# A change to a kernel

A Trainium2 kernel in raw Bass. Each change is traced through the code before it is run; then its result is given, and at the end why.

## The inputs

From the reference program:

~~~python
D_MODEL = 1024
BATCH = 1
SEQ = 256
DEPTH = 2
HEAD_DIM = 64
LRU_WIDTH = D_MODEL // 2
LRU_BLOCKS = LRU_WIDTH // HEAD_DIM
SB_HEADS = D_MODEL // 256
FOX_HEADS = D_MODEL // 256
SB_WIDTH = SB_HEADS * HEAD_DIM
FOX_WIDTH = FOX_HEADS * HEAD_DIM
D_MIX = LRU_WIDTH + SB_WIDTH + FOX_WIDTH
CONV_WIDTH = 4
LRU_C = 8.0
D_FF = 2816
Q_BLOCK = 128
N_SUB = 3
EPS = 1e-6
SPLIT_SIZES = (LRU_WIDTH, LRU_WIDTH,
               SB_WIDTH, SB_WIDTH, SB_WIDTH,
               FOX_WIDTH, FOX_WIDTH, FOX_WIDTH,
               FOX_HEADS)
N_IN = sum(SPLIT_SIZES)
SPLIT_POINTS = tuple(int(v) for v in np.cumsum(SPLIT_SIZES)[:-1])
CHUNK = 64
NEG_INF = -1e30
N_MIXERS = 4
GROUP_W = D_MODEL // N_MIXERS
D_MIX_2 = N_MIXERS * GROUP_W
POOL_WINDOWS = (2, 4, 8, 16)
N_POOL_GROUPS = len(POOL_WINDOWS)
POOL_GROUP = GROUP_W // N_POOL_GROUPS
CA_HEADS = GROUP_W // HEAD_DIM
CA_LEFT_CHUNKS = 8
CA_MAX_REL = 256
CA_REL_SIZE = CHUNK + CA_MAX_REL
SA_HEADS = GROUP_W // HEAD_DIM
def setup_inputs(seed=0):
    out = dict(first_inputs(seed))
    for name, value in second_inputs(seed + 1).items():
        if name != "x":
            out[name + "_2"] = value
    return out
def setup_inputs(seed=0):
    import zlib
    import numpy as np
    out = dict(_drawn_inputs(seed))
    spreads = {}
    factors = {'b_rgate': 8.0,
     'b_igate': 8.0,
     'g_mix_2': 3.311,
     'pool_scale_2': 4.66,
     'ca_rel_2': 2.877,
     'mla_g_cq_2': 8.0,
     'mla_g_ckv_2': 7.61,
     'g_group_2': 4.321,
     'g_ffn_2': 4.576}
    for name, (base, spread) in spreads.items():
        noise = np.random.default_rng([zlib.crc32(name.encode()), seed]).standard_normal(out[name].shape)
        drawn = base * np.exp(spread * noise) if base else spread * noise
        out[name] = jnp.asarray(drawn.astype(out[name].dtype))
    for name, factor in factors.items():
        out[name] = (out[name] * factor).astype(out[name].dtype)
    return out
~~~

## The kernel

This version passes the check below. Parts that the changes do not touch are left out, as marked.

~~~python
from contextlib import ExitStack
import numpy as np
import concourse.bass as bass
from concourse import mybir
F32 = mybir.dt.float32
F32R = mybir.dt.float32r
ALU = mybir.AluOpType
ACT = mybir.ActivationFunctionType
AX = mybir.AxisListType
D = 1024
S = 256
KD = 8
# ... lines 13 to 40 left out
SUBS = [("ffn", 0, 0), ("mix1", 0, 1), ("ffn", 0, 2), ("ffn", 1, 0), ("mix1", 1, 1), ("ffn", 1, 2),
        ("mix2", 0, 0), ("ffn", 0, 1), ("mix2", 1, 0), ("ffn", 1, 1)]
NSUB = len(SUBS)
NTICK = {"ffn": 33, "mix1": 14, "mix2": 14}
# ... lines 45 to 61 left out
ROUNDS = {"mix1": ((0, 1, 2, 3), (6, 7, 4, 5)), "mix2": ((6, 7, 0, 1), (4, 5, 2, 3))}
OTILES = {"mix2": ((6, 0), (0, 0), (6, 1), (0, 1), (4, 0), (4, 1), (2, 0), (2, 1))}
BRANCH_AT = (6, 4)
OUT0 = {6: 0, 8: 8}
SHARE_AT = {"mix1": (21, 21, 21, 23), "mix2": (21, 22, 23, 23)}
# ... lines 67 to 72 left out
def build(nc, A):
    ctx = ExitStack()
    with ctx:
# ... lines 76 to 89 left out
        SQ = sb("SQ", [128, KD, S])
# ... lines 91 to 110 left out
        s_hi, s_lo, s_half = sem("s_hi"), sem("s_lo"), sem("s_half")
# ... lines 112 to 133 left out
        s_z, s_zl, s_zs, s_zh, s_zr, s_cum, s_ze, s_spv, s_fsel = (sem("s_" + k) for k in (
            "z", "zl", "zs", "zh", "zr", "cum", "ze", "spv", "fsel"))
# ... lines 136 to 141 left out
        s_op2, s_xp = sem("s_op2"), sem("s_xp")
        s_pn, s_inv = sem("s_pn"), sem("s_inv")
        s_bsq, s_badd, s_bss, s_br, s_by, s_bh, s_bl = (sem("s_" + k) for k in ("bsq", "badd", "bss", "br", "by", "bh", "bl"))
# ... lines 145 to 155 left out
        def v3(ap, a):
            return ap.rearrange("p (a s) -> p a s", a=a)
# ... lines 158 to 160 left out
        for n, (kind, l, j) in enumerate(SUBS):
            UNIT0.append(len(units))
            if kind == "mix1":
                units += [(A[f"win{l}"][i], HALF) for i in range(8)] + [(A[f"winv{l}"][i], HALF) for i in range(2)]
                units += [(A[f"wout{l}"][i], HALF) for i in range(4)]
            elif kind == "mix2":
# ... lines 167 to 192 left out
        def half_of(i):
            n = units[i // 2][1]
            if NSPLIT <= i < BEGIN:
                return WHX[:, i - NSPLIT, 0:n], WLX[:, i - NSPLIT, 0:n]
            if BEGIN <= i < EXTRA:
                return WX[:, 2 * (i - BEGIN), 0:n], WX[:, 2 * (i - BEGIN) + 1, 0:n]
            return WH[:, i % NSPLIT, 0:n], WL[:, i % NSPLIT, 0:n]
# ... lines 200 to 220 left out
        SBV = v3(scr(512), 2)
        FXV = v3(scr(512), 2)
# ... lines 223 to 246 left out
        YH = nc.alloc_sbuf_tensor_at("YH", [128, KD, S], F32R, offset=scr_at)
        YL = nc.alloc_sbuf_tensor_at("YL", [128, KD, S], F32R, offset=scr_at + 4 * KD * S)
# ... lines 249 to 293 left out
        def modulated(i, j):
            if i < FIRST_ADA:
                return s_mod0, FIRST_MODS.index(("ada", i, j)) + 1
# ... lines 297 to 318 left out
        def summed(n, c):
            last = depth_of(n) * (c + 1) - 1
            if last % 8 == 7:
                return s_half, down_half(n) + last // 8 + 1
# ... lines 323 to 325 left out
        def summed2(n, r, c):
            k, k0 = (len(ROUNDS[SUBS[n][0]][i]) for i in (r, 0))
            last = (k0 * KD if r else 0) + k * c + k - 1
            if last % 8 == 7:
                return s_half, down_half(n) + last // 8 + 1
            return s_op2, 8 * MIX_AT[n] + 4 * r + c // 2 + 1
        def out_banks(n, r):
            return (((0, 1, 2, 3), (4, 5, 0, 1)) if SUBS[n][0] == "mix1" else ((0, 1), (2, 3, 0, 1)))[r]
        def out_bank2(n, r, c):
            banks = out_banks(n, r)
            return PS[:, banks[c % len(banks)], 0:256]
# ... lines 337 to 342 left out
        def gains_of(n):
            return f"gmix{SUBS[n][1]}" if SUBS[n][0] == "mix1" else f"ggroup{SUBS[n][1]}"
# ... lines 345 to 353 left out
        def _(e):
# ... lines 355 to 360 left out
            for p, (kind, i, j) in enumerate(loads):
                if p == 1:
                    e.dma_start(x_rows, A["x"].rearrange("(t p) d -> p t d", p=128)).then_inc(s_xload, 16)
                if p >= NSLOT:
                    was, o, side = loads[p - NSLOT]
                    if was == "half":
                        e.wait_ge(s_lo, o + 1)
# ... lines 368 to 387 left out
        def _(e):
# ... lines 389 to 467 left out
            for n, (kind, l, _) in enumerate(SUBS):
# ... lines 469 to 472 left out
                if kind == "mix1":
# ... lines 474 to 476 left out
                    for t in range(2):
                        e.wait_ge(s_inv, 2 * l + t + 1)
                        inverse = stat[t][:, 12:16].rearrange("p (h o) -> p h o", o=1).to_broadcast([128, 4, 128 * (t + 1)])
                        e.tensor_tensor(softmax_of(t), softmax_of(t), inverse, ALU.mult).then_inc(s_pn, 1)
# ... lines 481 to 502 left out
        def _(e):
            def mm(out, lhsT, rhs, start=True, stop=True, skip=False):
                return e.matmul(out, lhsT, rhs, start=start, stop=stop, skip_group_check=skip)
            def narrow(out, moving):
                mm(out[0:4, :], WF[:, 0, 0:4], moving)
            def cols(i, n, out, first, paced=False):
                wh, wl = (v3(w, KD) for w in half_of(i))
                e.wait_ge(s_hi, i + 1)
# ... lines 511 to 513 left out
                if first:
                    e.wait_ge(s_lo, i + 1)
                    for k in range(KD):
                        e.wait_ge(s_hh, 8 * n + k + 1)
                        mm(out, wh[:, k, :], HH[:, k, 0:S], start=k == 0, stop=False)
                        mm(out, wl[:, k, :], HH[:, k, 0:S], start=False, stop=False)
                    for k in range(KD):
                        e.wait_ge(s_hl, 8 * n + k + 1)
                        last = mm(out, wh[:, k, :], HL[:, k, 0:S], start=False, stop=k == KD - 1)
                else:
                    for k in range(KD):
                        mm(out, wh[:, k, :], HH[:, k, 0:S], start=k == 0, stop=False)
                        mm(out, wh[:, k, :], HL[:, k, 0:S], start=False, stop=False)
                    e.wait_ge(s_lo, i + 1)
                    for k in range(KD):
                        last = mm(out, wl[:, k, :], HH[:, k, 0:S], start=False, stop=k == KD - 1)
                last.then_inc(s_half, 1)
            def begun(h):
                return PS[:, up_bank(h // 2), 256 * (h % 2):256 * (h % 2) + 256]
            def first_pair(k, h):
                wh, wl = (v3(w, KD) for w in half_of(h))
                if k == 0:
                    e.wait_ge(s_lo, h + 1)
                    if h % 2 == 0:
                        e.wait_ge(s_x0, h // 2 + 1)
                mm(begun(h), wh[:, k, :], HH[:, k, 0:S], start=k == 0 and h % 2 == 0, stop=False, skip=True)
                mm(begun(h), wl[:, k, :], HH[:, k, 0:S], start=False, stop=False, skip=True)
            def first_rest(k, h):
                wh = v3(half_of(h)[0], KD)
                return mm(begun(h), wh[:, k, :], HL[:, k, 0:S], start=False, stop=k == KD - 1, skip=True)
# ... lines 544 to 553 left out
            def first_paced(k):
                e.wait_ge(s_xn, 2)
                e.wait_ge(s_hh, k + 1)
                e.wait_ge(s_lo, 1)
                mm(PS[0:4, 4, 0:256], half_of(0)[0][:, 0:4], HH[:, k, 0:S])
            def first_products():
# ... lines 560 to 576 left out
                for halves in ((0, 1, 2, 3), (4, 5, 6, 7)):
                    first_pairs((7,), halves)
                    e.wait_ge(s_hl, 8)
                    for h in halves:
                        first_rest(7, h).then_inc(s_half, 1)
# ... lines 582 to 586 left out
            def early(n, p, b):
                i = 2 * UNIT0[n] + p
                wh, wl = (v3(w, KD) for w in half_of(i))
# ... lines 590 to 592 left out
                e.wait_ge(s_hi, i + 1)
                if p == 3:
                    e.wait_ge(s_lo, i + 1)
                    for k in range(KD):
                        mm(out, wh[:, k, :], HH[:, k, 0:S + 2], start=k == 0, stop=False)
                        mm(out, wh[:, k, :], HL[:, k, 0:S + 2], start=False, stop=False)
                        mm(out, wl[:, k, :], HH[:, k, 0:S + 2], start=False, stop=k == KD - 1).then_inc(s_free if k < KD - 1 else s_half, 1)
                    return
                last_chunk = KD - 1 if p == 0 else KD
                for k in range(last_chunk):
                    if p == 0:
                        e.wait_ge(s_yl, 8 * (n - 1) + k + 1)
                    mm(out, wh[:, k, :], HH[:, k, 0:S + 2], start=k == 0, stop=False)
                    if p == 1 and k == 6 and SUBS[n - 1][0] != "ffn":
                        sum_squares(n)
                    mm(out, wh[:, k, :], HL[:, k, 0:S + 2], start=False, stop=False)
                e.wait_ge(s_lo, i + 1)
                for k in range(last_chunk):
                    last = mm(out, wl[:, k, :], HH[:, k, 0:S + 2], start=False, stop=k == KD - 1)
                if p == 0:
# ... lines 613 to 616 left out
                    mm(out, wh[:, k, :], HH[:, k, 0:S + 2], start=False, stop=False)
                    mm(out, wh[:, k, :], HL[:, k, 0:S + 2], start=False, stop=False)
                    last = mm(out, wl[:, k, :], HH[:, k, 0:S + 2], start=False, stop=True)
                last.then_inc(s_half, 1)
            def early_pair(n):
                h = 2 * UNIT0[n]
                outs = [PS[:, 2 + p, 0:S + 2] for p in range(2)]
                whs, wls = ([v3(half_of(h + p)[i], KD) for p in range(2)] for i in range(2))
                e.wait_ge(s_x, 8 * n - 3)
                for p in range(2):
                    e.wait_ge(s_hi, h + p + 1)
# ... lines 628 to 637 left out
                for p in range(2):
                    e.wait_ge(s_lo, h + p + 1)
                    for k in range(KD):
                        last = mm(outs[p], wls[p][:, k, :], HH[:, k, 0:S + 2], start=False, stop=k == KD - 1)
                    last.then_inc(s_half, 1)
            def columns(n, u, b, freed, between=None):
                if freed:
                    e.wait_ge(s_proj, PROJ0[n] + freed)
                cols(2 * UNIT0[n] + 2 * u, n, PS[:, b, 0:256], u == 2, u == 2)
                if between:
                    between()
                cols(2 * UNIT0[n] + 2 * u + 1, n, PS[:, b, 256:512], False)
            def tokens(n, u, b, freed, between):
                e.wait_ge(s_proj, PROJ0[n] + freed)
                for i in range(2):
                    h = 2 * UNIT0[n] + 2 * u + i
                    wh, wl = (v3(w, 4) for w in half_of(h))
                    e.wait_ge(s_hi, h + 1)
                    for t in range(2):
                        out, q = PS[:, b, 256 * t:256 * t + 256], slice(128 * t, 128 * t + 128)
                        for k in range(4):
                            mm(out, HH[:, 4 * i + k, q], wh[:, k, :], start=i == 0 and t == 0 and k == 0, stop=False, skip=True)
                            mm(out, HL[:, 4 * i + k, q], wh[:, k, :], start=False, stop=False, skip=True)
                    e.wait_ge(s_lo, h + 1)
                    for t in range(2):
                        out, q = PS[:, b, 256 * t:256 * t + 256], slice(128 * t, 128 * t + 128)
                        for k in range(4):
                            last = mm(out, HH[:, 4 * i + k, q], wl[:, k, :], start=False, stop=i == 1 and k == 3, skip=True)
                    last.then_inc(s_half, 1)
                    if i == 0:
                        between()
            def turned_out(n, o):
                e.wait_ge(s_od, o + 1)
                if tile_ahead(n, o) >= 0:
                    e.wait_ge(s_ol, tile_ahead(n, o) + 1)
# ... lines 673 to 678 stand in the diff
                for c in range(KD):
                    out = out_bank2(n, r, c)
                    if r == 0 and c >= len(out_banks(n, 0)):
                        e.wait_ge(s_xp, m8 + c + 1 - len(out_banks(n, 0)))
                    if r == 1 and c in (2, 3):
                        e.wait_ge(s_xp, m8 + c + 5)
                    if r == 1 and c >= 4:
# ... lines 686 to 691 stand in the diff
                        wh, wl = (v3(w, KD) for w in half_of(h))
                        if i % 8 == 0:
# ... lines 694 to 701 stand in the diff
                        mm(out, wh[:, i % 8, :], YL[:, k, :], start=False, stop=False)
                        if i % 8 == 0:
                            e.wait_ge(s_lo, h + 1)
                        last = mm(out, wl[:, i % 8, :], YH[:, k, :], start=False, stop=j == len(ks) - 1)
                        if i % 8 == 7:
                            last.then_inc(s_half, 1)
                        elif j == len(ks) - 1:
                            last.then_inc(s_op2, 1)
                    for step in between.get(c, ()):
                        step()
            def turned_back(c):
                e.wait_ge(*((s_xg, c + 1) if c < KD - 1 else (s_xgl, 1)))
                for t in range(2):
                    last = e.transpose(PS[:, (6 if c < 4 else 0) + t, 128 * (c % 4):128 * (c % 4) + 128], XG[:, c, 128 * t:128 * t + 128], ident1)
                if c % 4 == 3:
                    last.then_inc(s_xt, 1)
            def token_sums(c):
                for t in range(2):
                    last = mm(PS[:, 2, t:t + 1], SQ[:, c, 128 * t:128 * t + 128], one, start=c < KD - 1 and t == 0,
                              stop=c == KD - 1, skip=True)
                return last
            def out_proj(n, xh, xl, ready):
                kt = depth_of(n)
                h0 = down_half(n)
                for i in range(KD * kt):
                    c, k, g = i // kt, i % kt, i % 8
                    h = h0 + i // 8
                    wh, wl = (v3(w, KD) for w in half_of(h))
                    if g == 0:
                        e.wait_ge(s_hi, h + 1)
                    if k == 0 and chunk_ahead(n, c) >= 0:
                        e.wait_ge(s_x, 8 * n + chunk_ahead(n, c) + 1)
# ... lines 734 to 736 left out
                    mm(out, wh[:, g, :], xh(k), start=k == 0, stop=False)
                    mm(out, wh[:, g, :], xl(k), start=False, stop=False)
                    if g == 0:
                        e.wait_ge(s_lo, h + 1)
                    last = mm(out, wl[:, g, :], xh(k), start=False, stop=k == kt - 1)
                    if g == 7:
                        last.then_inc(s_half, 1)
                    elif k == kt - 1:
# ... lines 745 to 755 left out
            def ffn(n):
                j = FFN_AT[n]
                paced = (4, 5, 7) if n == 0 else (2, 3) if SUBS[n - 1][0] == "mix1" else (2,)
                if n == 0:
                    first_products()
                for f in range(BEGIN // 2 if n == 0 else 0, NF):
                    if f >= 5:
                        e.wait_ge(s_glu, NF * j + f - 4)
                    for part in range(2):
                        if n > 0 and f == 0 and SUBS[n - 1][0] == "mix1":
                            if part == 0:
                                early_pair(n)
                        elif n > 0 and f < 2:
# ... lines 769 to 773 left out
            def mixer1(n):
# ... lines 775 to 785 left out
                def forget(ks):
                    e.wait_ge(s_wfh, l + 1)
                    for k in ks:
                        mm(PS[0:36, 6, 0:256], WF[:, l, 4 * k:4 * k + 36], HH[:, k, 0:S], start=k == 0, stop=k == KD - 1, skip=True)
                        last = mm(PS[0:4, 6, 0:256], WF[:, l, 4 * k:4 * k + 4], HL[:, k, 0:S], start=False, stop=k == KD - 1, skip=True)
                    if KD - 1 in ks:
# ... lines 792 to 823 left out
                def fox_values():
# ... lines 825 to 827 left out
                    for p in range(2):
                        last = by_channels(0, p, lambda kt, h: FXV[:, kt, 64 * h:64 * h + 64],
# ... lines 830 to 832 left out
                def branch_squares(i):
                    e.wait_ge(s_badd, 2 * l + i + 1)
                    mm(branch_sums(i), ones, squares[:, 0, :]).then_inc(s_bss, 1)
# ... lines 836 to 856 left out
                def stick_values():
# ... lines 858 to 860 left out
                    for p in range(2):
                        last = by_channels(1, p, lambda kt, h: SBV[:, kt, 64 * h:64 * h + 64],
# ... lines 863 to 865 left out
                    e.wait_ge(s_apt, r0 + 2)
                    e.wait_ge(s_gnsum, l + 1)
                    mm(PS[:, 7, 0:256], ones, GT[:, 0, :]).then_inc(s_gnss, 1)
                def beside_sbv():
                    fox_turn(0, 0)
                    fox_turn(1, 0)
                    stick_scores(1)
                    fox_turn(1, 1)
                    recurrence_sums()
                for p in range(4):
                    early(n, p, 2 + p)
                columns(n, 2, 0, 0)
                columns(n, 3, 1, 0, lambda: (gate(0), gate(1), forget(range(4))))
                columns(n, 4, 0, 3, lambda: (gate(2), gate(3), forget(range(4, KD))))
                columns(n, 5, 1, 4)
                columns(n, 6, 0, 5)
                head_sums()
                columns(n, 7, 1, 6)
                e.wait_ge(s_fox, l + 1)
                e.wait_ge(s_F, l + 1)
                e.wait_ge(s_fsel, 32)
                e.wait_ge(s_sig, 4 * l + 4)
                fox_score(0)
                fox_score(1)
                def beside_fxv():
                    e.wait_ge(s_proj, p0 + 8)
                    stick_scores(0)
                tokens(n, 8, 0, 7, beside_fxv)
                tokens(n, 9, 1, 8, beside_sbv)
                stick_sums(0)
                fox_values()
                out_round(n, 0, {
# ... lines 898 to 904 stand in the diff
                l = SUBS[n][1]
                h0 = 2 * UNIT0[n]
                a0, r0, p0, o0 = ATT0[n], TR0[n], PROJ0[n], OUT0[n]
                def latent(u, b, freed):
                    e.wait_ge(s_proj, p0 + freed)
                    out = PS[:, b, 0:256]
                    for i in range(2):
                        h = h0 + 2 * u + i
                        wh, wl = (v3(w, 4) for w in half_of(h))
                        e.wait_ge(s_hi, h + 1)
                        for k in range(4):
                            mm(out, wh[:, k, :], HH[:, 4 * i + k, 0:S], start=i == 0 and k == 0, stop=False)
                            mm(out, wh[:, k, :], HL[:, 4 * i + k, 0:S], start=False, stop=False)
                        e.wait_ge(s_lo, h + 1)
                        for k in range(4):
                            last = mm(out, wl[:, k, :], HH[:, 4 * i + k, 0:S], start=False, stop=i == 1 and k == 3)
                        last.then_inc(s_half, 1)
                def index_scores(t, g):
                    m = 128 * (t + 1)
                    per = 512 // m
                    if t + g > 0:
                        e.wait_ge(s_relu, 6 * l + 2 * (t + g))
                    for i in range(per):
                        for j in range(2):
                            rows = slice(64 * j, 64 * j + 64)
                            last = mm(PS[:, 4 + j, m * i:m * i + m], IQ[rows, g * per + i, 128 * t:128 * t + 128], IK[rows, 0:m])
                            if i == per - 1:
                                last.then_inc(s_tk, 1)
                def index_rows():
                    for t in range(2):
                        last = e.transpose(PS[:, 7, 128 * t:128 * t + 128], SKI[:, 128 * t:128 * t + 128], ident1)
                    last.then_inc(s_savt, 1)
# ... lines 937 to 1118 left out
            for n, (kind, l, _) in enumerate(SUBS):
# ... lines 1120 to 1122 left out
                if kind == "mix1":
                    mixer1(n)
                elif kind == "mix2":
# ... lines 1126 to 1129 left out
        def _(e):
# ... lines 1131 to 1137 left out
            def hi_half(i):
                u = i // 2
                if u >= len(units):
                    return
                w = units[u][1]
                e.wait_ge(*landed(("half", i, 0)))
                if i >= EXTRA:
                    e.wait_ge(s_half, (i % NSPLIT if i < EXTRA + NSPLIT else i - NSPLIT) + 1)
                e.activation(half_of(i)[0], slot_of(("half", i, 0))[:, 0:w], ACT.Copy).then_inc(s_hi, 1)
            def hi(u):
                hi_half(2 * u)
                hi_half(2 * u + 1)
# ... lines 1150 to 1163 left out
            def normalised(m):
                for c in range(KD):
# ... lines 1166 to 1168 left out
                    else:
                        e.wait_ge(s_half, 2 * UNIT0[m] + 4)
# ... lines 1171 to 1186 left out
            def down(n):
                for u in range(NTICK[SUBS[n][0]])[-depth_of(n) // 2:]:
                    if u > NF:
                        hi(UNIT0[n] + u + 1)
# ... lines 1191 to 1200 left out
            def ffn(n):
# ... lines 1202 to 1205 left out
                def gate(f):
                    e.wait_ge(s_half, 2 * (UNIT0[n] + f) + 2)
# ... lines 1208 to 1228 left out
                if n > 0:
# ... lines 1230 to 1232 left out
                    hi(UNIT0[n] + 3)
# ... lines 1234 to 1237 left out
                for f in range(2 if n > 0 else 6, NF):
                    if n > 0 and f == 2:
                        rounded(0)
                    elif n > 0 or f > 6:
                        hi(UNIT0[n] + f + 1)
# ... lines 1243 to 1270 left out
            def tile_out(n, o):
                at, t = OTILES[SUBS[n][0]][o - OUT0[n]]
                e.wait_ge(s_ot, o + 1)
                for c in range(2):
                    last = e.activation(YH[:, at + c, 128 * t:128 * t + 128], PS[:, turn_bank(n, o), 256 + 128 * c:384 + 128 * c], ACT.Copy,
                                        scale=vec(gains_of(n), at + c))
                last.then_inc(s_oh, 1)
            def mixer1(n):
                l = SUBS[n][1]
                u0, h0 = UNIT0[n], 2 * UNIT0[n]
                a0, r0, p0 = ATT0[n], TR0[n], PROJ0[n]
                def projected(u, out, b, scale=1.0):
                    e.wait_ge(s_half, h0 + 2 * u + 2)
                    e.activation(out, pair(b), ACT.Copy, scale=scale).then_inc(s_proj, 1)
                def gate_out(i):
                    e.wait_ge(s_gate, 4 * l + i + 1)
                    for g in range(2):
                        bias = VEC[f"br{l}"] + 4 * g + i
                        last = e.activation(G[:, i, g, :], PS[:, 2 + i, 256 * g:256 * g + 256], ACT.Sigmoid,
                                            bias=VC[:, bias:bias + 1], scale=1.0)
                    last.then_inc(s_sig, 1)
                def stick_logs(p):
                    z, l_ = PS[:, 2 + 2 * p:4 + 2 * p, 0:384], SBL[p]
                    e.wait_ge(s_z, 4 * l + 2 * p + 2)
                    step(e.activation(l_, z, ACT.Abs))
                    step(e.activation(l_, l_, ACT.Exp, scale=-1.0))
                    e.activation(l_, l_, ACT.Ln, bias=one, scale=1.0).then_inc(s_zl, 1)
                def stick_high(p):
                    e.wait_ge(s_zs, 2 * l + p + 1)
                    e.activation(SBH[p][:, :, :], SBS[p], ACT.Copy).then_inc(s_zh, 1)
                def stick_weights(p):
                    e.wait_ge(s_cum, 2 * l + p + 1)
                    e.activation(SBL[p], PS[:, 2 + 2 * p:4 + 2 * p, 0:384], ACT.Exp).then_inc(s_ze, 1)
                def exponents(t):
                    p3, s3, st = softmax_of(t), score_bank(n, (2, 4)[t], t), stat[t]
                    e.wait_ge(s_amx, a0 + t + 1)
                    for h in range(4):
                        last = e.activation(p3[:, h, :], s3[:, h, :], ACT.Exp, bias=st[:, h:h + 1], scale=1.0,
                                            accum_out=st[:, 8 + h:9 + h])
                    last.then_inc(s_aex, 1)
                def by_keys(r):
                    e.wait_ge(s_atr, r0 + r + 1)
# ... lines 1313 to 1318 stand in the diff
                    step(e.activation(root, branch_sums(i), ACT.Ln, bias=eps, scale=1.0 / 256))
                    e.activation(root, root, ACT.Exp, scale=-0.5).then_inc(s_br, 1)
                def branch_high(i):
                    e.wait_ge(s_by, 2 * l + i + 1)
                    at = BRANCH_AT[i]
                    e.activation(YH[:, at:at + 2, :], branch_unit(i), ACT.Copy).then_inc(s_bh, 1)
                F1 = FT[0:4, 1, :]
                hi_half(2 * u0 + 4)
                normalised(n)
                shifted(n, 0, LX[:, 0:2, 3:259])
                hi_half(2 * u0 + 5)
                hi_half(2 * u0 + 6)
                shifted(n, 1, LX[:, 2:4, 3:259])
                hi_half(2 * u0 + 7)
                projected(2, LG[:, 0:2, :], 0)
                hi(u0 + 4)
                gate_out(0)
                gate_out(1)
                projected(3, LG[:, 2:4, :], 1)
                gate_out(2)
                gate_out(3)
                e.wait_ge(s_proj, p0 + 4)
                e.activation(GT, LG, ACT.Square).then_inc(s_gelusq, 1)
                hi(u0 + 5)
                e.wait_ge(s_sig, 4 * l + 4)
                e.wait_ge(s_prep, 1)
                for i in range(4):
                    c = 8 * l + i
                    e.activation(TT[:, i, :], G[:, i, 0, :], ACT.Tanh, scale=spl[:, c:c + 1])
                e.wait_ge(s_gelup, l + 1)
                e.activation(GT, GT, ACT.Sigmoid, scale=2.0 * GELU_C).then_inc(s_lrut, 1)
                projected(4, FXR[:, 0:2, :], 0)
                hi(u0 + 6)
                lnexp()
                for i in range(4):
                    c = 8 * l + i
                    last = e.activation(AA[:, i, :], G[:, i, 0, :], ACT.Exp, scale=spl[:, c + 4:c + 5])
                last.then_inc(s_lrue, 1)
                e.wait_ge(s_fabs, l + 1)
                step(e.activation(F1, F1, ACT.Exp, scale=-1.0))
                e.activation(F1, F1, ACT.Ln, bias=one[0:4, :], scale=1.0).then_inc(s_fln, 1)
                projected(5, FXR[:, 2:4, :], 1)
                sq = v3(FSQ, 4)
                e.wait_ge(s_proj, p0 + 6)
                e.activation(sq, FXR, ACT.Square).then_inc(s_fxsq, 1)
                hi(u0 + 7)
                e.wait_ge(s_om, l + 1)
                step(e.activation(TT, TT, ACT.Ln, bias=tiny, scale=1.0))
                e.activation(TT, TT, ACT.Exp, scale=0.5).then_inc(s_mult, 1)
                e.wait_ge(s_fxss, l + 1)
                for b in range(2):
                    half = sq[:, 2 * b:2 * b + 2, :]
                    step(e.activation(half, pair(6 + b), ACT.Ln, bias=eps, scale=1.0 / 64))
                    e.activation(half, half, ACT.Exp, scale=-0.5).then_inc(s_fxr, 1)
                projected(6, SBQ, 0, 0.125)
                hi(u0 + 8)
                hi(u0 + 9)
                e.wait_ge(s_half, h0 + 16)
                e.activation(SBK, pair(1), ACT.Copy).then_inc(s_proj, 1)
# ... lines 1378 to 1407 stand in the diff
                branch_high(1)
                hi_half(2 * u0 + 25)
                hi(u0 + 13)
                for c in range(KD):
                    renewed(n, c)
                    if c in (2, 3):
                        hi_half(2 * u0 + 26 + c)
                hi_half(2 * u0 + 30)
            def mixer2(n):
                l = SUBS[n][1]
                u0, h0 = UNIT0[n], 2 * UNIT0[n]
                a0, r0, p0, o0 = ATT0[n], TR0[n], PROJ0[n], OUT0[n]
                def landed_in(u):
                    e.wait_ge(s_half, h0 + 2 * u + 2)
                def projected(u, out, b, scale=1.0):
                    landed_in(u)
                    e.activation(out, pair(b), ACT.Copy, scale=scale).then_inc(s_proj, 1)
                def by_head(dst, b):
                    src = pair(b)
                    e.activation(dst[0:64, 0:4:2, :], src[0:64, :, :], ACT.Copy)
                    return e.activation(dst[0:64, 1:4:2, :], src[64:128, :, :], ACT.Copy)
                def positive(t, g):
                    m = 128 * (t + 1)
                    per = 512 // m
                    rl = RL[t][:, 0:8 * m].rearrange("p (h k) -> p h k", h=8)
                    for j in range(2):
                        e.wait_ge(s_tk, 6 * l + 2 * (t + g) + j + 1)
                        e.activation(rl[:, 2 * g * per + j:2 * (g + 1) * per:2, :], v3(PS[:, 4 + j, :], per), ACT.Relu).then_inc(s_relu, 1)
                def exponents2(a, t, scale, turns):
                    p3, s3, s4, st = softmax2_of(a, t), score_bank(n, 2, t), score_pair(2, t), stat[a % 2]
                    at = 4 if a < a0 + 2 else 0
                    e.wait_ge(s_amx, a + 1)
# ... lines 1440 to 1453 left out
                hi(u0 + 3)
# ... lines 1455 to 1463 left out
                hi(u0 + 4)
# ... lines 1465 to 1473 left out
                hi(u0 + 5)
# ... lines 1475 to 1479 left out
                hi(u0 + 6)
                e.wait_ge(s_mq, l + 1)
                by_head(QH, 3).then_inc(s_mkv, 1)
                projected(5, SAQ, 1, 0.125)
# ... lines 1484 to 1488 left out
                hi(u0 + 7)
# ... lines 1490 to 1493 left out
                projected(6, PU[:, :, 16:272], 0)
                exponents2(a0, 0, rq[:, 0:1], r0)
                hi(u0 + 8)
                by_keys(r0, 0, a0)
                exponents2(a0 + 1, 1, rq[:, 1:2], r0)
                projected(7, CAQ, 1, 0.125)
                hi(u0 + 9)
# ... lines 1501 to 1505 left out
                projected(8, CAV, 0)
# ... lines 1507 to 1518 left out
                projected(9, CAK, 1)
# ... lines 1520 to 1537 left out
                hi(u0 + 13)
# ... lines 1539 to 1604 left out
            for n, (kind, l, _) in enumerate(SUBS):
                if n == 1:
                    e.wait_ge(s_const_rest, 16)
                if kind == "mix1":
                    mixer1(n)
                elif kind == "mix2":
# ... lines 1611 to 1623 left out
        def _(e):
# ... lines 1625 to 1635 left out
            def lo_half(i):
                u = i // 2
                if u >= len(units):
                    return
                w = units[u][1]
                wh, wl = half_of(i)
                e.wait_ge(s_hi, i + 1)
                tt(wl, slot_of(("half", i, 0))[:, 0:w], wh.bitcast(F32), ALU.subtract).then_inc(s_lo, 1)
            def lo(u):
                lo_half(2 * u)
                lo_half(2 * u + 1)
# ... lines 1647 to 1655 left out
            def share(n, q):
                if q < 2 * ADA_N[n]:
                    ada_half(*half_panel(n, q))
# ... lines 1659 to 1684 left out
            def early(n, u, out):
                e.wait_ge(s_r, n)
                e.wait_ge(s_half, 2 * (UNIT0[n] + u) + 2)
# ... lines 1688 to 1690 left out
            def gates(n):
# ... lines 1692 to 1695 left out
                elif n < 6:
# ... lines 1697 to 1703 left out
            def down(n):
# ... lines 1705 to 1707 left out
                for t in range(first, NTICK[kind]):
                    if t > NF:
                        lo(UNIT0[n] + t + 1)
# ... lines 1711 to 1718 left out
            def ffn(n):
# ... lines 1720 to 1729 left out
                if n > 0:
                    lo(UNIT0[n] + 1)
# ... lines 1732 to 1754 left out
                for f in range(2 if n > 0 else 6, NF):
                    if n > 0 or f > 6:
                        lo(UNIT0[n] + f + 1)
# ... lines 1758 to 1768 left out
            def tile_rest(n, o):
# ... lines 1770 to 1772 left out
                for c in range(2):
                    last = stt(YL[:, at + c, q], PS[:, turn_bank(n, o), 256 + 128 * c:384 + 128 * c], vec(gains_of(n), at + c),
                               YH[:, at + c, q].bitcast(F32), ALU.mult, ALU.subtract)
                last.then_inc(s_ol, 1)
            def partial(n, c):
                e.wait_ge(*summed2(n, 0, c))
                stt(X[:, c, :], out_bank2(n, 0, c), MOD[:, 24 * n + 16 + c:24 * n + 17 + c], X[:, c, :], ALU.mult,
                    ALU.add).then_inc(s_xp, 1)
            def renewal(n):
# ... lines 1782 to 1784 left out
                for c in range(KD):
                    e.wait_ge(*summed2(n, 1, c))
                    stt(X[:, c, :], out_bank2(n, 1, c), MOD[:, 24 * n + 16 + c:24 * n + 17 + c], X[:, c, :], ALU.mult,
# ... lines 1788 to 1790 left out
                    elif c > 0:
# ... lines 1792 to 1797 left out
                if SUBS[n][0] == "mix1":
                    lo_half(2 * u0 + 28)
                lo_half(2 * u0 + 29)
            def mixer1(n):
# ... lines 1802 to 1822 left out
                def maxima(t):
                    e.wait_ge(s_asc, a0 + t + 1)
                    e.tensor_reduce(stat[t][:, 0:4], score_bank(n, (2, 4)[t], t), AX.X, ALU.max, negate=True).then_inc(s_amx, 1)
                def inverse(t):
                    st = stat[t]
                    e.wait_ge(s_aex, a0 + t + 1)
                    e.reciprocal(st[:, 12:16], st[:, 8:12]).then_inc(s_inv, 1)
                def branch_sum(i):
                    e.wait_ge(s_bsq, 2 * l + i + 1)
                    tt(squares[:, 0, :], squares[:, 0, :], squares[:, 1, :], ALU.add).then_inc(s_badd, 1)
                def branch_units(i):
                    e.wait_ge(s_br, 2 * l + i + 1)
                    for c in range(2):
                        last = stt(branch_unit(i)[:, c, :], branch_out(i)[:, c, :], vec(gains_of(n), BRANCH_AT[i] + c), root, ALU.mult, ALU.mult)
                    last.then_inc(s_by, 1)
                def branch_rest(i):
                    e.wait_ge(s_bh, 2 * l + i + 1)
                    at = BRANCH_AT[i]
                    tt(YL[:, at:at + 2, :], branch_unit(i), YH[:, at:at + 2, :].bitcast(F32), ALU.subtract).then_inc(s_bl, 1)
# ... lines 1842 to 1853 left out
                lo(u0 + 1)
                norm(n)
                lo_half(2 * u0 + 4)
                early(n, 0, LX[:, 0:2, 3:259])
                normalised(n)
                lo_half(2 * u0 + 5)
                early(n, 1, LX[:, 2:4, 3:259])
                conv(0)
                lo_half(2 * u0 + 6)
                conv(1)
                lo_half(2 * u0 + 7)
                conv(2)
                conv(3)
                lo(u0 + 4)
                e.wait_ge(s_gelusq, l + 1)
                step(ts(GT, GT, 0.044715, 1.0, ALU.mult, ALU.add))
                tt(GT, GT, LG, ALU.mult).then_inc(s_gelup, 1)
                lo(u0 + 5)
                e.wait_ge(s_sig, 4 * l + 4)
                tt(U, U, G[:, :, 1, :], ALU.mult)
                e.wait_ge(s_wf, l + 1)
                step(e.tensor_copy(F1, PS[32:36, 6, 0:256]))
                step(stt(F0, PS[0:4, 6, 0:256], VC[0:4, VEC[f"bf{l}"]:VEC[f"bf{l}"] + 1], F1, ALU.add, ALU.add))
                stt(F1, F0, -1.0, F0, ALU.mult, ALU.max).then_inc(s_fabs, 1)
                lo(u0 + 6)
                q = G[:, :, 0, :]
                e.wait_ge(s_lrue, l + 1)
                step(tt(q, AA, AA, ALU.mult))
                stt(TT, q, 1.0, TT, ALU.add, ALU.mult).then_inc(s_om, 1)
                e.wait_ge(s_fln, l + 1)
                step(stt(F0, F0, 0.0, F1, ALU.min, ALU.subtract))
                step(e.tensor_tensor_scan(F1, F0, F0, 0.0, ALU.add, ALU.bypass))
                e.wait_ge(s_zero1, 3)
                every = F1.rearrange("p (o s) -> p o s", o=1).to_broadcast([4, 4, 256])
                ts(FK[64:68, :, :], every, -1.0, None, ALU.mult, None)
# ... lines 1889 to 1943 stand in the diff
                renewal(n)
            def mixer2(n):
                l = SUBS[n][1]
                u0 = UNIT0[n]
                a0, r0, p0, o0 = ATT0[n], TR0[n], PROJ0[n], OUT0[n]
                rq = SM_[:, 118:120]
                def index_sum(t):
                    m = 128 * (t + 1)
                    rl = RL[t][:, 0:8 * m].rearrange("p (h k) -> p h k", h=8)
                    sc = SC[t][:, 0:m]
                    e.wait_ge(s_sav, l + 1)
                    for h in range(8):
                        e.wait_ge(s_relu, 6 * l + (min(h, 1) + 1 if t == 0 else 3 + 2 * (h // 4) + min(h % 4, 1)))
                        ins = stt(sc, rl[:, h, :], IW[:, t, h:h + 1], chunk_of[t] if h == 0 else sc, ALU.mult, ALU.add)
                        if h < 7:
                            step(ins)
                    ins.then_inc(s_wsum, 1)
                def largest(t, rounds):
                    m = 128 * (t + 1)
                    m8 = stat[2 + t][:, 0:8]
                    for r in rounds:
                        src = SC[t][:, 0:m] if r == 0 else WK[t][:, 0:m]
                        if r == 0:
                            e.wait_ge(s_wsum, 2 * l + t + 1)
                        step(e.max(m8, src))
                        step(e.match_replace(WK[t][:, 0:m], m8, src, LOWEST))
                def selected(t):
                    m = 128 * (t + 1)
                    wk = WK[t][:, 0:m]
                    step(tt(wk, wk, SC[t][:, 0:m], ALU.not_equal))
                    ts(WKR[t][:, :], wk, BIG, -BIG, ALU.mult, ALU.add).then_inc(s_sel, 1)
                def key_turn():
# ... lines 1976 to 2040 left out
                lo(u0 + 1)
# ... lines 2042 to 2047 left out
                lo(u0 + 3)
                lo(u0 + 4)
# ... lines 2050 to 2052 left out
                lo(u0 + 5)
# ... lines 2054 to 2060 left out
                lo(u0 + 7)
# ... lines 2062 to 2067 left out
                lo(u0 + 8)
# ... lines 2069 to 2094 left out
                share(n, 0)
                maxima2(a0 + 4, 0)
                lo_half(2 * u0 + 22)
                partial(n, 0)
                share(n, 1)
                lo_half(2 * u0 + 23)
                inverses(a0 + 3)
                partial(n, 1)
# ... lines 2103 to 2105 left out
                partial(n, 2)
                unit_rows(n, o0 + 5)
                tile_rest(n, o0 + 4)
                share(n, 2)
                partial(n, 3)
                unit_rows(n, o0 + 6)
                share(n, 3)
                attended2(a0 + 5, o0 + 7)
                lo_half(2 * u0 + 24)
                partial(n, 4)
                tile_rest(n, o0 + 5)
                unit_rows(n, o0 + 7)
                partial(n, 5)
                lo_half(2 * u0 + 25)
                tile_rest(n, o0 + 6)
                partial(n, 6)
                tile_rest(n, o0 + 7)
                partial(n, 7)
# ... lines 2124 to 2183 left out
            for n, (kind, l, _) in enumerate(SUBS):
                if n == 1:
                    e.wait_ge(s_const_rest, 16)
                if kind == "mix1":
                    mixer1(n)
                elif kind == "mix2":
# ... lines 2190 to 2235 left out
def lay_out(a):
# ... lines 2237 to 2254 left out
    for l in range(2):
# ... lines 2256 to 2285 left out
        out[f"wout{l}"] = np.concatenate([blocks(wo[list(ks)].reshape(-1, 1024)) for ks in ROUNDS["mix1"]])
# ... lines 2287 to 2318 left out
        out[f"wout2_{l}"] = np.concatenate([blocks(w[list(ks)].reshape(-1, 1024)) for ks in ROUNDS["mix2"]])
# ... lines 2320 to 2345 left out
~~~

## The check

Each version is built for the chip and then run in the instruction-level simulator with its race detector on. The run must end, and the outputs must be finite and agree with the reference within bounds. A version can fail by a data race, a semaphore race, a deadlock, NaN or inf, wrong values, a read of memory that it has not written, or a refusal by the build. The simulator fills memory that was never written with NaN and refuses most reads of bytes that still belong to an earlier tile.

## Change 1, to the kernel above

~~~diff
--- before.py
+++ after.py
@@ -673,6 +673,21 @@
                 for c in range(2):
                     last = e.transpose(PS[:, turn_bank(n, o), 256 + 128 * c:384 + 128 * c], OT[o % 4][:, 128 * c:128 * c + 128], ident1)
                 last.then_inc(s_ot, 1)
+            def out_begin(n, h):
+                ks = ROUNDS["mix1"][1]
+                wh, wl = (v3(w, KD) for w in half_of(h))
+                e.wait_ge(s_hi, h + 1)
+                for j0 in (0, 2):
+                    e.wait_ge(s_bl, 2 * SUBS[n][1] + BRANCH_AT.index(ks[j0]) + 1)
+                    for c in range(2):
+                        out = out_bank2(n, 1, c)
+                        for j in (j0, j0 + 1):
+                            mm(out, wh[:, 4 * c + j, :], YH[:, ks[j], :], start=j == 0, stop=False)
+                            mm(out, wh[:, 4 * c + j, :], YL[:, ks[j], :], start=False, stop=False)
+                            e.wait_ge(s_lo, h + 1)
+                            last = mm(out, wl[:, 4 * c + j, :], YH[:, ks[j], :], start=False, stop=j == 3)
+                        if j0 == 2:
+                            last.then_inc(s_half if c else s_op2, 1)
             def out_round(n, r, between):
                 ks, hr = ROUNDS[SUBS[n][0]][r], down_half(n) + r * len(ROUNDS[SUBS[n][0]][0])
                 m8 = 8 * MIX_AT[n]
@@ -686,6 +701,10 @@
                         e.wait_ge(s_x, 8 * n + c - 3)
                     if r == 0 and c == (6 if SUBS[n][0] == "mix1" else 7):
                         narrow(out, YH[:, ks[0], :])
+                    if r == 1 and c < 2 and SUBS[n][0] == "mix1":
+                        if c == 1:
+                            out_begin(n, hr)
+                        continue
                     for j, k in enumerate(ks):
                         i = len(ks) * c + j
                         h = hr + i // 8
@@ -694,8 +713,6 @@
                             e.wait_ge(s_hi, h + 1)
                         if c == 0 and SUBS[n][0] == "mix1" and k < 4:
                             e.wait_ge(s_gnl, 4 * SUBS[n][1] + k + 1)
-                        elif c == 0 and SUBS[n][0] == "mix1":
-                            e.wait_ge(s_bl, 2 * SUBS[n][1] + BRANCH_AT.index(k - k % 2) + 1)
                         elif c == 0:
                             e.wait_ge(s_ol, tile_ready(n, k))
                         mm(out, wh[:, i % 8, :], YH[:, k, :], start=j == 0, stop=False)
@@ -898,7 +915,7 @@
                     0: (lambda: e.wait_ge(s_proj, p0 + 10),),
                     1: (lambda: stick_sums(1), lambda: branch_squares(0), lambda: e.wait_ge(s_ze, 2 * l + 1)),
                     2: (stick_values,),
-                    4: (lambda: branch_squares(1),),
+                    3: (lambda: branch_squares(1),),
                 })
                 out_round(n, 1, {})
             def mixer2(n):
@@ -1313,6 +1330,8 @@
                     e.activation(PT[:, r, :], PS[:, 6 + r % 2, :], ACT.Copy).then_inc(s_apt, 1)
                 def branch_squared(i):
                     e.wait_ge(*((s_spv, l + 1) if i else (s_apv, a0 + 2)))
+                    if i:
+                        e.wait_ge(s_by, 2 * l + 1)
                     e.activation(squares, branch_out(i), ACT.Square).then_inc(s_bsq, 1)
                 def branch_root(i):
                     e.wait_ge(s_bss, 2 * l + i + 1)
@@ -1378,30 +1397,32 @@
                 exponents(0)
                 exponents(1)
                 stick_logs(0)
-                projected(8, FXV, 0)
                 e.wait_ge(s_ylru, l + 1)
                 e.activation(GT, LG, ACT.Square).then_inc(s_gnsq, 1)
-                hi(u0 + 10)
+                projected(8, FXV, 0)
+                stick_high(0)
                 by_keys(0)
                 by_keys(1)
-                stick_high(0)
                 e.wait_ge(s_gnss, l + 1)
                 step(e.activation(GT[:, 0, :], PS[:, 7, 0:256], ACT.Ln, bias=eps, scale=1.0 / 512))
                 e.activation(GT[:, 0, :], GT[:, 0, :], ACT.Exp, scale=-0.5).then_inc(s_gnr, 1)
+                hi_half(2 * u0 + 20)
                 by_keys(2)
                 stick_logs(1)
                 for k in range(4):
+                    if k == 2:
+                        projected(9, SBV, 1)
                     e.wait_ge(s_gny, 4 * l + k + 1)
                     e.activation(YH[:, k, :], LG[:, k, :], ACT.Copy).then_inc(s_gnh, 1)
                 stick_weights(0)
-                projected(9, SBV, 1)
+                hi_half(2 * u0 + 21)
                 stick_high(1)
                 branch_squared(0)
                 stick_weights(1)
                 branch_root(0)
                 hi_half(2 * u0 + 22)
+                branch_squared(1)
                 branch_high(0)
-                branch_squared(1)
                 hi_half(2 * u0 + 23)
                 branch_root(1)
                 hi_half(2 * u0 + 24)
@@ -1889,55 +1910,57 @@
                 ts(FQ[96:100, :, :], every, 1.0, None, ALU.mult, None).then_inc(s_F, 1)
                 lo(u0 + 7)
                 head_norms()
-                lo(u0 + 8)
-                maxima(0)
-                lo_half(2 * u0 + 18)
-                maxima(1)
-                lo_half(2 * u0 + 19)
-                inverse(0)
+                lo_half(2 * u0 + 16)
                 e.wait_ge(s_mult, l + 1)
                 step(tt(TT, TT, U, ALU.mult))
-                inverse(1)
+                maxima(0)
                 for i in range(3):
                     e.tensor_tensor_scan(U[:, i, :], AA[:, i, :], TT[:, i, :], 0.0, ALU.mult, ALU.add)
                 step(e.tensor_tensor_scan(U[:, 3, :], AA[:, 3, :], TT[:, 3, :], 0.0, ALU.mult, ALU.add))
+                maxima(1)
+                lo_half(2 * u0 + 17)
+                inverse(0)
                 e.wait_ge(s_gelu, l + 1)
                 tt(LG, U, GT, ALU.mult).then_inc(s_ylru, 1)
+                inverse(1)
+                lo_half(2 * u0 + 18)
                 stick_softplus(0)
                 e.wait_ge(s_gnsq, l + 1)
                 step(tt(GT[:, 0:2, :], GT[:, 0:2, :], GT[:, 2:4, :], ALU.add))
                 tt(GT[:, 0, :], GT[:, 0, :], GT[:, 1, :], ALU.add).then_inc(s_gnsum, 1)
-                lo(u0 + 10)
                 stick_rest(0)
+                lo_half(2 * u0 + 19)
                 e.wait_ge(s_gnr, l + 1)
                 for k in range(4):
                     stt(LG[:, k, :], LG[:, k, :], vec(f"gmix{l}", k), GT[:, 0, :], ALU.mult, ALU.mult).then_inc(s_gny, 1)
+                lo_half(2 * u0 + 20)
                 stick_softplus(1)
                 for k in range(4):
                     e.wait_ge(s_gnh, 4 * l + k + 1)
                     tt(YL[:, k, :], LG[:, k, :], YH[:, k, :].bitcast(F32), ALU.subtract).then_inc(s_gnl, 1)
                 stick_rest(1)
+                lo_half(2 * u0 + 21)
                 branch_sum(0)
                 share(n, 0)
-                share(n, 1)
-                share(n, 2)
                 gates(n)
                 partial(n, 0)
                 branch_units(0)
                 lo_half(2 * u0 + 22)
+                branch_sum(1)
                 partial(n, 1)
-                branch_sum(1)
                 branch_rest(0)
                 lo_half(2 * u0 + 23)
                 partial(n, 2)
-                partial(n, 3)
                 branch_units(1)
                 lo_half(2 * u0 + 24)
                 branch_rest(1)
+                partial(n, 3)
+                share(n, 1)
                 partial(n, 4)
                 lo_half(2 * u0 + 25)
+                share(n, 2)
+                partial(n, 5)
                 share(n, 3)
-                partial(n, 5)
                 partial(n, 6)
                 partial(n, 7)
                 gains(n + 1)
~~~

### Trace

**Step 1. The hunks.**
- PE gains `out_begin(n, h)`. It reads half `h`, `YH`/`YL` chunks 6, 7, 4, 5, writes PSUM banks 4 and 5, and touches `s_hi`, `s_bl`, `s_lo`, `s_op2`, `s_half`.
- `out_round` skips c = 0 and 1 in round 1 of mix1 and calls `out_begin` at c == 1.
- The `s_bl` wait branch leaves the generic loop.
- `branch_squares(1)` moves from after c = 4 to after c = 3.
- ACT `branch_squared(1)` gains a wait on `s_by`.
- The ACT order changes: `projected(8)`, `stick_high(0)`, `hi(u0 + 10)` split in two, `projected(9)` inside the k loop, `branch_squared(1)` before `branch_high(0)`.
- The DVE order changes: maxima, inverses, the `lo_half` calls for 16 to 21, `branch_sum(1)`, the partials, and shares 1 and 2.

**Step 2. Does `out_begin` compute the same products?** `ks = (6, 7, 4, 5)`. The old loop had i = 4c + j, so c = 0 used wh columns 0..3 and c = 1 used 4..7, both in half hr = down_half + 4. The new code reads `wh[:, 4 * c + j, :]` with `YH[:, ks[j], :]`. First trip: j0 = 0, c = 0, j = 0, column 0 with chunk 6, start true. Middle: j0 = 0, c = 1, j = 1, column 5 with chunk 7. Last: j0 = 2, c = 1, j = 3, column 7 with chunk 5, stop true. All three products per (c, j) are present, so the sums match.

**Step 3. Two open groups.** `out_banks(n, 1)` is (4, 5, 0, 1), so c = 0 lies in bank 4 and c = 1 in bank 5. The Trainium skill's PSUM page says the first matmul of a group clears bits only in its own 2 KiB bank. The start in bank 5 therefore leaves the partial sum in bank 4 intact. Each bank gets one start, at j == 0.

**Step 4. Counts.** Consumer `summed2(n, 1, 0)`: last = 32 + 3 = 35, and 35 % 8 = 3, so it waits on `s_op2` at 8·MIX_AT + 5. The producer is `s_op2` at c = 0, j = 3, once. For c = 1, last = 39, so `s_half` reaches down_half + 5, raised once at c = 1, j = 3. Neither fires for j0 = 0. The s_op2 increment still precedes the s_half one, and the counts hold.

**Step 5. Waits lost with `continue`.** The printed guards for c = 0, 1 in round 1 are none; `c in (2, 3)` and `c >= 4` remain. The mix1 round-1 `between` is `{}`. The `s_bl` wait is replaced: `BRANCH_AT.index(6)` = 0 gives 2l + 1, and `BRANCH_AT.index(4)` = 1 gives 2l + 2. `s_hi` and `s_lo` for the half are both waited. At c ≥ 2 in round 1 nothing new is needed, since PE has passed both `s_bl` values.

**Step 6. Is bank 5 free earlier?** The old code touched bank 5 only after branch 1 was wholly finished. The new code writes it after branch 0's `s_bl`. The stick p = 1 scores occupy `PS[:, 4:6, 0:384]`, and ACT reads them last in `stick_weights(1)`, before `branch_root(0)`, which precedes `s_br`, `s_by`, `s_bh` and `s_bl` of branch 0. That reader is ordered. The places of `branch_out(1)` and `branch_sums(1)` are in lines left out. Bank 4 was already written before branch 1's `s_bl` in the passing code, but that says nothing of bank 5. This remains a reserve against the forecast.

**Step 7. `squares` and `root`.** ACT overwrites `squares` for i = 1. The last readers of branch 0's content are DVE `branch_sum(0)` and the PE matmul; `branch_root(0)` on ACT waits for `s_bss` 2l + 1, after both. `root` is rewritten by `branch_root(1)` and read by DVE `branch_units(0)`. The added `e.wait_ge(s_by, 2 * l + 1)` replaces the one inside the moved `branch_high(0)` and closes that pair.

**Step 8. Cycle at the branches?** ACT at `branch_squared(1)` needs `s_spv` and `s_by`. PE reaches `stick_values` after round 0, c = 2, needing halves 20 and 21, with no `s_xp`. DVE reaches `branch_units(0)` after share 0, gates and `partial(n, 0)`, which needs c = 0 only. Then `lo_half(22)` finds `hi_half(22)` already issued, and `branch_sum(1)` meets `s_bsq` 2l + 2. PE after c = 3 gets `s_badd`, then c = 4 gets `s_xp` from partial 0. `branch_rest(0)` needs `branch_high(0)`, which stands right after `branch_squared(1)`. `branch_root(1)` needs `s_bss`, given after c = 3. PE at c = 7 needs partial 3, behind `branch_rest(1)`; that needs `branch_high(1)`, which ACT reaches with nothing from c = 7. No ring forms.

**Step 9. Cycle earlier?** ACT waits on `s_ylru` before `projected(8)`. DVE before `s_ylru` needs `s_asc` from PE, `s_gelu` from GpSimd, and `s_aex` from exponents 0, `s_mult` and `s_hi` for 16, 17; the last three are all ahead on ACT. PE tokens(8) gets lo 16 and 17 before `s_ylru`, so `projected(8)` clears. `stick_high(0)` wants `s_zs`, from the softplus chain, which sits before `s_gnr` on DVE and needs only `stick_logs(0)` and `lo_half(18)`. `by_keys` wants tokens(9)'s middle, which needs lo 18; the printed order gives it. `lo_half(19)` comes before DVE waits on `s_gnr`, so tokens(9) ends and `projected(9)` at k == 2 clears: DVE has issued all four `s_gny` without waiting on `s_gnh`. `lo_half(20)` needs `hi_half(20)`, before `by_keys(2)`. `lo_half(21)` needs `hi_half(21)`, after `stick_weights(0)`; its `s_cum` comes from `stick_sums(0)` before round 0. `stick_rest(1)` precedes it and needs `stick_high(1)`, reachable.

**Step 10. `s_proj` order.** SBK gives p0 + 8, FXV p0 + 9, SBV p0 + 10, in the same order as before. tokens(9) waits for 8 and round 0's step for 10, so no wait can be met by the wrong increment.

**Step 11. Load slots.** `SHARE_AT` keeps (21, 21, 21, 23), while DVE now consumes share 1 after half 24 and share 2 after half 25. If those numbers are half indices and each share is one load, the order is h21, a0, a1, a2, h22, h23, a3, h24. Half 24 stands five loads behind a1, so a ring of five slots would stall and six or more would not. `NSLOT` and the list are left out, so no cycle is shown.

**Step 12. U, TT and LG on DVE.** `step(tt(TT, TT, U))` completes before the scans, and the last scan is stepped before `tt(LG, U, GT)`. The moved maxima and inverses touch only `stat` and the scores. `stick_high(0)` moves ahead of two `by_keys`; whether `SBH[0]` shares bytes with a softmax buffer is in unprinted lines.

**Step 13. Weighing.** No fault follows from the printed lines. The riskiest new access is PE's early write of bank 5; branch 0's `s_bl` wait closes it against the stick readers, while the placement of branch 1's banks stays unseen. Next comes the slot ring, a possible deadlock. The forecast is a pass, with a race in bank 5 or a load stall as the alternatives.

Verdict before the run: it passes the check (chance of passing: 66 in 100).

### Result

The version passed the check. It also gave the right result on a Trainium2 chip.

## Why change 1 passed

A near version failed with a data race:

~~~text
RaceCondition: Single-core race (core 0)
WRITE(SQ) without proper synchronization with prior op READ(SQ) which is DVE instruction #356, but this WRITE is only synchronized with DVE instructions through #350.
Prior Instruction I-21069 : DVE TensorScalarPtr out=[dt.float32@SQ_set+1280:[[2048, 128], [1, 256]]] in=[dt.float32@PS_set+3328:[[4096, 128], [1, 256]], dt.float32@VC_set+155:[[508, 128], [1, 1]], dt.float32@SQ_set+768:[[2048, 128], [1, 256]]] op0=AluOpType.mult reverse0=False op1=AluOpType.mult reverse1=False apply_transpose=False is_tensor_scalar_addr=False is_scalar_tensor_tensor=True is_tensor_tensor_scan=False negate_second_output=False  update:S[s_by]++1
[cut]
~~~

From that version to this one:

~~~diff
--- before.py
+++ after.py
@@ -1331,4 +1331,6 @@
                 def branch_squared(i):
                     e.wait_ge(*((s_spv, l + 1) if i else (s_apv, a0 + 2)))
+                    if i:
+                        e.wait_ge(s_by, 2 * l + 1)
                     e.activation(squares, branch_out(i), ACT.Square).then_inc(s_bsq, 1)
                 def branch_root(i):
~~~

The narrowest place is ACT's second `branch_squared`. The passing kernel had `branch_high(0)` first, whose `e.wait_ge(s_by, 2 * l + 1)` held ACT until DVE's `branch_units(0)` had finished. The change puts `branch_squared(1)` ahead of it, so the added `if i:` wait on `s_by` must restore that order.

The near version lacks only that wait. Its message names the DVE read. Instruction I-21069 takes `PS_set+3328` (bank 6, second half), a gain from `VC_set+155` and `SQ_set+768`, writes `SQ_set+1280` and updates `s_by`. That matches the c = 1 trip of `branch_units(0)`, with `root` at `SQ_set+768`. The writer is cut. It is likely the Square into `squares`: it is the only printed ACT write between the missing wait and `branch_high(0)`, which waits for `s_by` itself. So `squares` and `root` likely share bytes of SQ; their definitions are left out. `s_spv` says nothing of DVE's read.

The rule comes from the message: a write needs a semaphore path from the earlier read by the other engine. The split group in `out_begin` keeps one start each in banks 4 and 5, and by the Trainium skill's PSUM page a start clears bits in its own bank only.

The trace in hindsight. The forecast was right. Step 7 decided it, by naming the added `s_by` wait, but with the wrong pair. It is true that "`root` is rewritten by `branch_root(1)`", but that the added wait "closes that pair" is false: `branch_high(0)` still stands before `branch_root(1)` and waits for `s_by` 2l + 1, so that pair was already ordered. Its list of the last readers of `squares`, `branch_sum(0)` and the PE matmul, is also incomplete if `root` shares those bytes, because `branch_units(0)` reads them later. The wait guards the Square of `branch_squared(1)`, likely over `root`'s bytes. The counts of steps 4, 8 and 10 hold when recounted. The run settles step 6's doubt about bank 5, step 11's slot ring and step 12's `SBH[0]` for this version; all three rested on left-out lines.

To carry over. When a step on one engine is moved ahead of another, list the waits the other carried and check every buffer the moved step writes, including bytes shared under another name, against readers those waits had covered.
